# A change to a kernel

A Trainium2 kernel in raw Bass. Each change is traced through the code before it is run; then its result is given, and at the end why.

## The inputs

From the reference program:

~~~python
D_MODEL = 1024
BATCH = 1
SEQ = 512
DEPTH = 1
GRID_W = 64
CTX_LEN = 256
MIX_WIDTH = D_MODEL
HG_WIDTH = MIX_WIDTH // 2
HG_HEADS = 4
HG_KDIM = 128
HG_KEYS = HG_HEADS * HG_KDIM
HG_VDIM = HG_WIDTH // HG_HEADS
SC_WIDTH = MIX_WIDTH - HG_WIDTH
CONV_W = 3
CHUNK = 32
N_EXPERTS = 16
EC_CAPACITY = 2
EXPERT_DFF = 2 * D_MODEL
N_MOD = 6
EPS = 1e-6
IN_COLS = 3 * HG_KEYS + 2 * HG_WIDTH + 3 * SC_WIDTH
PLE_DIM = 256
NSA_HEADS = 8
NSA_GROUPS = 2
NSA_HPG = NSA_HEADS // NSA_GROUPS
HEAD_DIM = 64
CMP_LEN = 32
CMP_STRIDE = 16
CMP_HIDDEN = 256
SEL_LEN = 64
SEL_TOP = 16
WINDOW = 512
Q_BLOCK = 128
FORCE_SCORE = 1e4
CONV_CH = 512
CONV_WIDTH = 31
D_FF = 2816
FFN_CONV_WIDTH = 3
NEG = -1e30
NSA_Q = NSA_HEADS * HEAD_DIM
NSA_KV = 3 * 2 * NSA_GROUPS * HEAD_DIM
NSA_GATE = 3 * NSA_HEADS
CONV_IN = 2 * CONV_CH
MERGE = 2 * D_MODEL
N_IN = NSA_Q + NSA_KV + NSA_GATE + CONV_IN + MERGE
_drawn_inputs = setup_inputs
def setup_inputs(seed=0):
    out = dict(first_inputs(seed))
    for name, value in second_inputs(seed + 1).items():
        if name != "x":
            out[name + "_2"] = value
    return out
def setup_inputs(seed=0):
    import zlib
    import numpy as np
    out = dict(_drawn_inputs(seed))
    spreads = {}
    factors = {'ctx': 7.592,
     'c_ctx': 8.0,
     'norm_mix': 4.583,
     'norm_ffn': 7.118,
     'hg_norm': 8.0,
     'g_mix_2': 2.791,
     'cmp_pos_k_2': 24.063,
     'cmp_pos_v_2': 22.939,
     'conv_b_2': 4.027,
     'conv_ln_g_2': 2.899,
     'conv_ln_b_2': 8.0,
     'b_conv_out_2': 4.956,
     'ffn_conv_b_2': 4.112,
     'g_ple_2': 27.463}
    for name, (base, spread) in spreads.items():
        noise = np.random.default_rng([zlib.crc32(name.encode()), seed]).standard_normal(out[name].shape)
        drawn = base * np.exp(spread * noise) if base else spread * noise
        out[name] = jnp.asarray(drawn.astype(out[name].dtype))
    for name, factor in factors.items():
        out[name] = (out[name] * factor).astype(out[name].dtype)
    return out
~~~

## The kernel

This version passes the check below. Parts that the changes do not touch are left out, as marked.

~~~python
from contextlib import ExitStack
import concourse.bass as bass
from concourse import mybir
F32 = mybir.dt.float32
F32R = mybir.dt.float32r
I32 = mybir.dt.int32
ALU = mybir.AluOpType
ACT = mybir.ActivationFunctionType
AX = mybir.AxisListType
P = 128
T = 512
D = 1024
# ... lines 13 to 17 left out
SEMS = (
    "hi", "lo_v", "pe_gla",
    "pe_pre", "pe_ada", "pe_proj", "pe_scores", "pe_scan", "pe_inter", "pe_fill", "pe_mix", "pe_route", "pe_gather",
    "pe_up", "pe_down", "pe_comb", "pe_sq", "pe_z", "pe_cmp", "pe_att", "pe_val", "pe_mrg", "pe_ffn", "pe_ple", "pe_fin",
# ... lines 22 to 24 left out
    "a_fin1", "v_fin1", "v_norm", "u2h", "u2l_v", "a_z", "v_z", "taps", "a_cmp", "v_cmp", "a_att", "v_att", "g_att",
# ... lines 26 to 33 left out
def build_program(nc, I, out):
    ctx = ExitStack()
    with ctx:
# ... lines 37 to 43 left out
        def val(name, *key):
            return at.get((name, *key) if key else name, 1) if counting else at[(name, *key) if key else name]
# ... lines 46 to 53 left out
        low, high = lay("low", 0, M, F32), lay("high", M, NW - M, F32)
# ... lines 55 to 346 left out
        def sync(sp):
# ... lines 348 to 387 left out
                        sp.wait_ge(s["pe_proj"], val("pe_proj", "cgate", 1, 1))
                    sp.dma_start(ada_in[i], I["w_ada"][0][128 * k:128 * k + 128, 2048 + 1024 * q:3072 + 1024 * q]
                                 ).then_inc(s[f"g{i}"], 16)
            ada_pieces(0, 12)
            for c in range(2, N1 - 1):
                sp.wait_ge(s[freed(c - 2)[0]], val(*freed(c - 2)))
                load_chunk(c)
                if c < 5:
                    ada_pieces(*((12, 16), (16, 26), (26, 32))[c - 2])
            sp.wait_ge(s[freed(N1 - 3)[0]], val(*freed(N1 - 3)))
            load_chunk(N1 - 1)
            sp.wait_ge(s["pe_inter"], val("pe_inter", 1, 3))
            sp.wait_ge(s["a_fill"], val("a_fill"))
            sp.wait_ge(s["v_fill"], val("v_fill"))
            sp.wait_ge(s["g_y"], val("g_y"))
            for i in range(2):
                sp.dma_start(xres[:, 2 * i:2 * i + 2, :], x_v[:, 2 * i:2 * i + 2, :]).then_inc(s[f"x{i}"], 16)
            for n in range(NBLK):
                p, r = divmod(n, 24)
                e = 2 * p + r % 2
                if r < 16:
                    k = r % 8 // 2
                    src = I["w_up" if r > 7 else "w_gate"][0, e][256 * k:256 * k + 256, :]
                    src = src.rearrange("(p r) n -> p (r n)", p=P)
                else:
                    k = (r - 16) // 2
                    src = I["w_down"][0, e][512 * k:512 * k + 512, :].rearrange("(p r) n -> p (r n)", p=P)
                if n == 2:
                    sp.wait_ge(s["v_mix"], val("v_mix", "on", 3))
                    sp.wait_ge(s["pe_mix"], val("pe_mix", "xr", 3, 1))
                    sp.dma_start(once_x, src).then_inc(s["mx"], 16)
                    continue
                if n == 7:
                    sp.dma_start(once_y, src[:, 0:3072]).then_inc(s["my"], 16)
                    sp.dma_start(once_z, src[:, 3072:4096]).then_inc(s["my"], 16)
                    continue
                m = NTH[n]
                i = m % NSLOT
                if m >= NSLOT:
                    used = moe_used(RING[m - NSLOT])
                    sp.wait_ge(s[used[0]], val(*used))
                elif n == 3:
                    sp.wait_ge(s["pe_mix"], val("pe_mix", "res", 3))
                elif n == 5:
                    sp.wait_ge(s["pe_mix"], val("pe_mix", "res", 7))
                if n < NBLK - 4:
                    sp.dma_start(moe_slot[i], src).then_inc(s[f"m{i}"], 16)
                    continue
                sp.dma_start(moe_slot[i][:, 0:2048], src[:, 0:2048]).then_inc(s[f"m{i}"], 16)
                if r % 2:
                    for name, c0, c1 in (("mg", 2048, 4096),) if k == 2 else (("mh", 2048, 3072), ("mq", 3072, 4096)):
                        for e_ in range(2):
                            src = I["w_down"][0, 14 + e_][512 * k:512 * k + 512, :].rearrange("(p r) n -> p (r n)", p=P)
                            sp.dma_start(moe_slot[NTH[n - 1 + e_] % NSLOT][:, c0:c1], src[:, c0:c1]).then_inc(s[f"{name}{e_}"], 16)
            for c in range(N1, NC_):
                if c < N1 + 2:
                    sp.wait_ge(s["pe_down"], val("pe_down", 7, 1 + c - N1))
                elif c != CK1 + 1:
                    sp.wait_ge(s[freed(c - 2)[0]], val(*freed(c - 2)))
                if c == GA1:
                    sp.wait_ge(s["pe_val"], val("pe_val", 6))
                load_chunk(c)
                if c == UP:
                    sp.dma_start(ptok, I["p_2"][0, 0].rearrange("(t p) d -> p t d", p=P)).then_inc(s["ptok"], 16)
            o_v = out[0].rearrange("(t p) d -> p t d", p=P)
            for t in (0, 2, 1, 3):
                name = "v_fin" if t > 1 else "a_fin"
                sp.wait_ge(s[name], val(name, "o", t))
                sp.dma_start(o_v[:, t, :], OUTT[:, t, :]).then_inc(s["out"], 16)
            sp.wait_ge(s["out"], 64)
        def moe_used(n):
            p, r = divmod(n // 2, 12)
            return ("pe_down", p, r - 8) if r >= 8 else ("pe_up", p, r // 4, r % 4)
        def freed(c):
            fixed = {ZF: ("pe_proj", "cgate", 0, 1), VI: ("pe_proj", "vctx", 1), ZB: ("pe_proj", "sigb", 3),
                     QC: ("pe_proj", "q", 3), GC: ("pe_proj", "gtok", 3), GATEC: ("pe_fill", "c", 3),
                     VC_: ("pe_fill", "v", 3), GATEB: ("pe_fill", "b", 3), WO: ("pe_mix", "res", 3),
                     WO + 1: ("pe_mix", "res", 7), CG: ("pe_z", "cg"), CV: ("pe_z", "ci", 3), KV: ("pe_z", "ct", 0),
                     KVG: ("pe_z", "ct", 2), Q2: ("pe_z", "q2", 3), CK1: ("pe_cmp", "rows"), CK1 + 1: ("pe_cmp", "rows"),
                     WO2: ("pe_mrg", "ya", 7), GA1: ("pe_mrg", "ga", 3), GA1 + 1: ("pe_mrg", "ga", 7),
                     CO2: ("pe_mrg", "yb", 7), GB1: ("pe_mrg", "gb", 3), GB1 + 1: ("pe_mrg", "gb", 7),
                     WO3: ("pe_mrg", "wo", 3), WO3 + 1: ("pe_mrg", "wo", 7), PLE: ("pe_ple", "e", 7),
                     PG: ("pe_ple", "pg", 3), PG + 1: ("pe_ple", "pg", 7)}
            if c in fixed:
                return fixed[c]
            if c < DN:
                return ("pe_ffn", "fv", 2 * (c - UP) + 1)
            h, i = divmod(c - DN, 3)
            return ("pe_ffn", "dn", h, KD[i][0] + KD[i][1] - 1)
        def tensor(pe):
            turn = {"order": list(range(8)), "i": 0}
            free, ready = {}, set()
            def after(b):
                if b in free:
                    pe.wait_ge(s[free[b][0]], val(*free[b]))
            def take(key, *reader):
                b = turn["order"][turn["i"] % len(turn["order"])]
                turn["i"] += 1
                after(b)
                free[b], bank_of[key] = reader, b
                return banks[b]
            def claim(b, key, *reader):
                after(b)
                free[b], bank_of[key] = reader, b
                return banks[b]
            def hold(key, *reader):
                o = take(key, *reader)
                i_ = turn["i"] % len(turn["order"])
                turn["order"] = [x_ for x_ in turn["order"][i_:] + turn["order"][:i_] if x_ != bank_of[key]]
                turn["i"] = 0
                return o
            def let_go(key):
                i_ = turn["i"] % len(turn["order"])
                turn["order"] = turn["order"][i_:] + turn["order"][:i_] + [bank_of[key]]
                turn["i"] = 0
            def weights(c, k, nk):
                q = ((k + 1) * 4 - 1) // nk
                for i in (q - 1, q):
                    if i >= 0 and (c, i) not in ready:
                        ready.add((c, i))
                        pe.wait_ge(s["lo_v"], val("lo_v", c, i))
# ... lines 509 to 520 left out
            def project(o, c, j, xh, xl, nk=8, m=128, ks=None):
                wh, wl = tiles(c, nk)
                z = slice(128 * j, 128 * j + m)
                for k in ks or range(nk):
                    weights(c, k, nk)
                    ins = three(o, wh[:, k, z], wl[:, k, z], xh[:, k, :], xl[:, k, :], k == 0, k == nk - 1)
                return ins
            def project_tokens(o, c, t, xh, xl):
                wh, wl = tiles(c, 8)
                z = slice(128 * t, 128 * t + 128)
                for k in range(8):
                    weights(c, k, 8)
# ... lines 533 to 570 left out
            def ctx_gate(c, d):
                wh, wl = tiles(c, 8)
                for h2 in range(2):
                    o = take(("cg", d, h2), "a_proj", "cg", d, h2)
                    pe.wait_ge(s["v_proj"], val("v_proj", "hc"))
                    for hh in range(2):
                        z = slice(256 * h2 + 128 * hh, 256 * h2 + 128 * hh + 128)
                        for k in range(8):
                            weights(c, k, 8)
# ... lines 580 to 597 left out
            for k in range(8):
# ... lines 599 to 604 left out
                weights(ZF, k, 8)
# ... lines 606 to 660 left out
            def gla(d):
# ... lines 662 to 666 left out
                def scored(t):
                    o = take(("sc", d, t), "v_gla", "sc", d, t)
                    z = slice(128 * t, 128 * t + 128)
                    for h in range(4):
                        ins = pe.matmul(o[:, 128 * h:128 * h + 128], gE[:, h, z], gD[:, h, z], start=True, stop=True)
                    up(ins, "pe_scores", d, t)
                scored(0)
                for t in range(4):
                    if t < 3:
                        scored(t + 1)
# ... lines 677 to 724 left out
            def wout(c, os_, js, ks, first, last_, *ready_key):
                wh, wl = tiles(c, 8)
                for k in ks:
                    weights(c, k, 8)
# ... lines 729 to 923 left out
            def four(c, os_, gen, xh, xl, between=()):
                wh, wl = tiles(c, 8)
                for k in range(8):
                    weights(c, k, 8)
# ... lines 928 to 942 left out
            for k in range(8):
                weights(CG, k, 8)
# ... lines 945 to 966 left out
            def columns(c, c0, m, i):
                o = take(("ct", i), "a_z", "ct", i)
                wh, wl = tiles(c, 8)
                for k in range(8):
                    weights(c, k, 8)
# ... lines 972 to 979 left out
            def scores(un, n):
                i, br = un // 2, un % 2
                ts_ = ([0, 1], [2], [3])[n]
                os_ = [take(("s", un, g, n), "v_att", "s", un, g, ts_[-1]) for g in range(2)]
# ... lines 984 to 989 left out
                up(ins, "pe_att", "s", un, n)
# ... lines 991 to 1038 left out
            def compressed():
                pe.wait_ge(s["v_cmp"], val("v_cmp", "kc"))
                for b in range(2):
                    o = take(("pc", 1), "v_att", "pc", 3) if b else claim(1, ("pc", 0), "v_att", "pc", 1)
                    for t in (2 * b, 2 * b + 1):
                        for i in range(4):
                            o4 = o[:, 256 * (t % 2):256 * (t % 2) + 256].rearrange("p (g i c) -> p g i c", g=2, i=4)
                            ins = pe.matmul(o4[:, :, i, :], q2[:, i, 128 * t:128 * t + 128], KC, start=True, stop=True)
                    up(ins, "pe_att", "pc", b)
            def compressed_turned():
                for g in range(2):
                    name = "v_att" if g else "a_att"
                    o = take(("pcT", g), name, "pcT", g)
                    pe.wait_ge(s["v_att"], val("v_att", "pcn"))
                    up(turn_blocks(o, [pcs[:, t, 128 * g:128 * g + 128] for t in range(4)]), "pe_att", "pcT", g)
            def turned(un, g):
                Pb = scored_at(un)
                pe.wait_ge(s["g_att"], val("g_att", un, g, 3))
                for n, kts in enumerate(([0], [1], [2, 3])):
                    reader = "turned_v" if n == 1 else "turned_a"
                    o = take(("pT", un, g, n), reader, un, g, n)
                    blocks = [(kt, t) for kt in kts for t in range(kt, 4)]
                    up(turn_blocks(o, [Pb[:, 1280 * g + off[t] + 128 * kt:1280 * g + off[t] + 128 * kt + 128]
                                       for kt, t in blocks]), "pe_att", "pT", un, g, n)
            def compressed_values(i):
                pe.wait_ge(s["v_att"], val("v_att", "pcT", 1))
                pe.wait_ge(s["a_att"], val("a_att", "pcT", 0))
                pe.wait_ge(s["v_cmp"], val("v_cmp", "vc"))
                for g in range(2):
                    ins = pe.matmul(banks[i % 2][64 * g:64 * g + 64, :], VC[32 * i:32 * i + 32, g, :],
                                    pcT[32 * i:32 * i + 32, g, :], start=False, stop=False, skip_group_check=True)
                if i == 0:
                    up(ins, "pe_cmp", "values")
            def values(un):
                i, br = un // 2, un % 2
                Tb, ob = PTr[un % 2], (un // 2) % 2
                if br == 0:
                    after(ob)
                    free[ob] = ("ol", i)
                elif i:
                    compressed_values(i)
                for kt in range(4):
                    n = min(kt, 2)
                    reader = "turned_v" if n == 1 else "turned_a"
                    for g in range(2):
                        pe.wait_ge(s[reader], val(reader, un, g, n))
                        ins = pe.matmul(banks[ob][64 * g:64 * g + 64, 128 * kt:512], VS[:, br, kt, 64 * g:64 * g + 64],
                                        Tb[:, 1280 * g + offk[kt]:1280 * g + offk[kt] + 512 - 128 * kt],
                                        start=br == 0 and kt == 0, stop=False, skip_group_check=True)
                up(ins, "pe_val", un)
            hidden_rows()
            for un in range(8):
                turned(un, 0)
                if un == 0:
                    hidden_turned()
                    pe.wait_ge(s["a_z"], val("a_z", "q2", 3))
                if un == 1:
# ... lines 1096 to 1113 stand in the diff
            for d in range(8):
                wh, wl = tiles(WO2, 4)
                o = take(("ya", d), "a_mrg", "ya", d)
                z = slice(128 * d, 128 * d + 128)
                for i in range(4):
                    weights(WO2, i, 4)
                    pe.wait_ge(s["ol"], val("ol", i))
                    ins = three(o[:, :], wh[:, i, z], wl[:, i, z], OH[:, i, :], OL[:, i, :], i == 0, i == 3)
                up(ins, "pe_mrg", "ya", d)
            for d in range(8):
                c, j = GA1 + d // 4, d % 4
                o = take(("ga", d), "a_mrg", "ga", d)
                if d == 0:
                    for k in range(8):
                        u2_ready(2, k)
                up(project(o[:, :], c, j, U2H, U2L), "pe_mrg", "ga", d)
            for d in range(8):
                o = take(("gb", d), "a_mrg", "gb", d)
                up(project(o[:, :], GB1 + d // 4, d % 4, U2H, U2L), "pe_mrg", "gb", d)
                if d == 2:
                    o = take(("mu",), "v_mrg", "xc", 3)
                    pe.wait_ge(s["v_mrg"], val("v_mrg", "mean", 3))
                    up(pe.matmul(o[:, :], onesC, csq[:, 0, :], start=True, stop=True), "pe_mrg", "mu")
                if d == 4:
                    o = take(("var",), "a_mrg", "var")
                    pe.wait_ge(s["v_mrg"], val("v_mrg", "vs", 3))
                    up(pe.matmul(o[:, :], onesC, csq[:, 0, :], start=True, stop=True), "pe_mrg", "var")
            for d in range(8):
                wh, wl = tiles(CO2, 4)
                o = take(("yb", d), "v_mrg", "gy", d)
                z = slice(128 * d, 128 * d + 128)
                pe.wait_ge(s["v_mrg"], val("v_mrg", "cl"))
                for i in range(4):
                    weights(CO2, i, 4)
                    ins = three(o[:, :], wh[:, i, z], wl[:, i, z], CH[:, i, :], CL[:, i, :], i == 0, i == 3)
                up(ins, "pe_mrg", "yb", d)
            up(four(WO3, [take(("wo", d), "xt", "wo", d) for d in range(4)], 0, U2H, U2L), "pe_mrg", "wo", 3)
            for j in range(4):
                o = take(("wo", 4 + j), "xt", "wo", 4 + j)
                up(project(o[:, :], WO3 + 1, j, U2H, U2L), "pe_mrg", "wo", 4 + j)
            os_ = [take(("fg" if j < 2 else "fv", j % 2), "v_ffn", "sfg" if j < 2 else "sfv", j % 2) for j in range(4)]
            up(four(UP, os_, 3, V2H, V2L, ((square_sum, 3, "a_ffn", "ln"),)), "pe_ffn", "fv", 1)
            for c in range(1, 11):
                for j in range(2):
                    t = 2 * c + j
                    for n, part in enumerate(("fg", "fv")):
                        o = take((part, t), "v_ffn", "s" + part, t)
                        up(project(o[:, :], UP + c, 2 * n + j, V2H, V2L), "pe_ffn", part, t)
            for h in range(2):
                os_ = [take(("dn", 4 * h + j), "xt", "dn", 4 * h + j) for j in range(4)]
                for i, (k0, nk) in enumerate(KD):
                    c = DN + 3 * h + i
                    wh, wl = tiles(c, nk)
                    for k in range(nk):
                        kk = k0 + k
                        n = 22 * h + kk
                        xh, xl = gh[n % 4]
                        weights(c, k, nk)
# ... lines 1172 to 1219 left out
        def scalar(a):
# ... lines 1221 to 1460 left out
            for w_ in range(2):
                a.wait_ge(s["v_z"], val("v_z", "kcr", w_))
                for g in range(2):
                    for l2 in range(2):
                        ins = copy(kcat[w_][64 * l2:64 * l2 + 64, g, 0:512 - l2], ct[w_][64 * g:64 * g + 64, l2:512])
                up(ins, "a_z", "kcat", w_)
            def plain(i, m):
                a.wait_ge(s["pe_z"], val("pe_z", "ct", i))
                if i < 2:
                    a.wait_ge(s["a_z"], val("a_z", "kcat", i))
                up(copy(ct[i][0:m, :], bank("ct", i)[0:m, :]), "a_z", "ct", i)
            a_divide(a, KVG)
            plain(0, 128)
            a_divide(a, Q2)
            plain(1, 128)
            plain(2, 24)
            def queries(i):
                a.wait_ge(s["pe_z"], val("pe_z", "q2", i))
                up(a.activation(q2[:, i, :], bank("q2", i)[:, :], ACT.Copy, scale=0.125), "a_z", "q2", i)
            def exps(un, g):
                Pb, nm, su = scored_at(un), st[un % 4][:, 0:8], st[un % 4][:, 8:16]
                a.wait_ge(s["v_att"], val("v_att", "nm", un))
                for t in range(4):
                    o = Pb[:, 1280 * g + off[t]:1280 * g + off[t] + 128 * (t + 1)]
                    j = 4 * g + t
                    up(a.activation(o, o, ACT.Exp, bias=nm[:, j:j + 1], scale=rt[:, t:t + 1], accum_out=su[:, j:j + 1]),
                       "a_att", "s", un, g, t)
            def turned(un, g):
                for n, kt, m in ((0, 0, 4), (2, 2, 3)):
                    a.wait_ge(s["pe_att"], val("pe_att", "pT", un, g, n))
                    if un > 1:
                        a.wait_ge(s["pe_val"], val("pe_val", un - 2))
                    o = PTr[un % 2][:, 1280 * g + offk[kt]:1280 * g + offk[kt] + 128 * m]
                    up(copy(o, bank("pT", un, g, n)[:, 0:128 * m]), "turned_a", un, g, n)
            def high_output(i):
                a.wait_ge(s["pe_val"], val("pe_val", 2 * i + 1))
                if i == 0:
                    a.wait_ge(s["pe_cmp"], val("pe_cmp", "values"))
                up(copy(OH[:, i, :], banks[i % 2][:, :]), "oh", i)
            queries(0)
            a.wait_ge(s["v_z"], val("v_z", "tk", 2))
            up(a.activation(flat(GT), flat(GT), ACT.Sigmoid), "a_z", "gt")
            queries(1)
            exps(0, 0)
            queries(2)
            exps(0, 1)
            exps(1, 0)
            queries(3)
            exps(1, 1)
            exps(2, 0)
            a.wait_ge(s["pe_cmp"], val("pe_cmp", "rows"))
            up(a.activation(hrow, bank("cm")[:, 0:256], ACT.Gelu_apprx_tanh), "a_cmp", "rows")
            for un in range(8):
                turned(un, 0)
                if un == 0:
                    a.wait_ge(s["pe_cmp"], val("pe_cmp", "hid"))
# ... lines 1517 to 1535 stand in the diff
            for d in range(8):
                a.wait_ge(s["pe_mrg"], val("pe_mrg", "ya", d))
                up(copy(YAo[:, d, :], bank("ya", d)[:, :]), "a_mrg", "ya", d)
                if d == 1:
                    a_divide(a, GA1)
            for d in range(8):
                a.wait_ge(s["pe_mrg"], val("pe_mrg", "ga", d))
                if d > 1:
                    a.wait_ge(s["v_mrg"], val("v_mrg", "ga", d - 2))
                up(a.activation(ytmp[d % 2], bank("ga", d)[:, :], ACT.Sigmoid), "a_mrg", "ga", d)
                if d in (1, 5):
                    a_divide(a, GA1 + 1 if d == 1 else GB1)
            for d in range(8):
                a.wait_ge(s["pe_mrg"], val("pe_mrg", "gb", d))
                up(a.activation(YB[d], bank("gb", d)[:, :], ACT.Sigmoid), "a_mrg", "gb", d)
                if d == 1:
                    a_divide(a, GB1 + 1)
                if d == 3:
                    for j in range(4):
                        a.wait_ge(s["v_mrg"], val("v_mrg", "xc", j))
                        up(a.activation(csq[:, j, :], CO[:, j, :], ACT.Square), "a_mrg", "csq", j)
                if d == 4:
                    a.wait_ge(s["pe_mrg"], val("pe_mrg", "var"))
                    up(a.activation(rs2, bank("var")[:, :], ACT.Ln, bias=epst), "a_mrg", "var")
                    a.wait_ge(s["a_mrg"], val("a_mrg", "var"))
                    up(a.activation(rs2, rs2, ACT.Exp, scale=-0.5), "a_mrg", "rs2")
                    a_divide(a, CO2)
                    for j in range(4):
                        a.wait_ge(s["v_mrg"], val("v_mrg", "xn", j))
                        up(a.activation(CO[:, j, :], CO[:, j, :], ACT.Silu, scale=col["ln_g"][:, j:j + 1],
                                        bias=col["ln_b"][:, j:j + 1]), "a_mrg", "co", j)
                    a.wait_ge(s["a_mrg"], val("a_mrg", "co", 3))
                    up(copy(CH, CO), "a_mrg", "ch")
            for d in range(8):
                a.wait_ge(s["v_mrg"], val("v_mrg", "gm", d))
                up(copy(U2H[:, d, :], YAo[:, d, :]), "a_mrg", "m", d)
                if d < 4:
                    a_divide(a, WO3, [d])
            a_divide(a, WO3 + 1)
            def gained(gen, d, gain, name):
                a.wait_ge(s["xt"], val("xt", name, d))
                up(a.activation(V2H[:, d, :], XT[:, d, :], ACT.Copy, scale=gain[:, d:d + 1]), "u2h", gen, d)
            for d in range(8):
                gained(3, d, col["g_ffn"], "wo")
                square(3, d, ("wo", d))
                if d == 3:
                    a_divide(a, UP)
            a_divide(a, UP + 1)
            inverse_root(rstd3, 3, "a_ffn")
            def centre_tap(part, o, t, n):
                a.wait_ge(s["v_ffn"], val("v_ffn", "s" + part, t))
                if t > 1:
                    a.wait_ge(s["v_ffn"], val("v_ffn", "gf", t - 2))
                up(a.activation(o, scaled_up[part], ACT.Identity, scale=col["fcw2"][:, n:n + 1],
                                bias=col["fcb"][:, n:n + 1]), "a_ffn", part, t)
            def hidden_high(n):
# ... lines 1592 to 1654 left out
        def vector(v):
            def bank(*key):
                return banks[bank_of[key]] if key in bank_of else banks[0]
            def own_wait(name):
                v.wait_ge(s[name], max(1, so_far(name)))
# ... lines 1660 to 2091 left out
            def conv_taps(n):
                for _ in range(n):
                    j, s_ = divmod(tap[0], 31)
                    tap[0] += 1
                    if s_ == 0:
                        ins = v.tensor_scalar(CO[:, j, :], CI[:, j, :], cw2[:, 120 + j:121 + j], col["conv_b"][:, j:j + 1],
                                              ALU.mult, ALU.add)
                    else:
                        k = 4 * (30 - s_) + j
                        v.wait_ge(s["taps"], val("taps", j, s_ - 1))
                        ins = v.scalar_tensor_tensor(out=CO[:, j, s_:], in0=CI[:, j, :T - s_], scalar=cw2[:, k:k + 1],
                                                     in1=CO[:, j, s_:], op0=ALU.mult, op1=ALU.add)
                    up(ins, "taps", j, s_)
# ... lines 2105 to 2108 left out
            for j in range(4):
# ... lines 2110 to 2112 left out
                own_wait("v_z")
                up(v.tensor_tensor(CI[:, j, :], CI[:, j, :], CO[:, j, :], ALU.mult), "v_z", "cm", j)
                own_wait("v_z")
                if j:
                    conv_taps(3)
                if j == 1:
                    v_divide(v, KV)
            def to_tokens(i, o, m):
                v.wait_ge(s["pe_z"], val("pe_z", "tk", i))
                up(v.tensor_tensor(o, v3(bank("tk", i)[:, 0:4 * m], 4), rt.unsqueeze(2).to_broadcast([P, 4, m]), ALU.mult),
                   "v_z", "tk", i)
            def scaled(o, key, m=P):
                v.wait_ge(s["pe_z"], val("pe_z", *key))
                return v.tensor_tensor(o, bank(*key)[0:m, :], rr[0:m, :], ALU.mult)
            def key_rows(br):
                v.wait_ge(s["pe_z"], val("pe_z", "kz", br))
                up(v.tensor_tensor(KR[:, br, :], bank("kz", br)[:, :], rr, ALU.mult), "v_z", "kz", br)
            up(scaled(ct[0], ("kcat", 0)), "v_z", "kcr", 0)
            conv_taps(4)
            up(scaled(ct[1], ("kcat", 1)), "v_z", "kcr", 1)
            conv_taps(5)
            key_rows(0)
            v_divide(v, KVG)
            v.wait_ge(s["a_z"], val("a_z", "kcat", 1))
            v.wait_ge(s["v_z"], val("v_z", "pad"))
            for w_, pos in enumerate((col["pos_k"], col["pos_v"])):
                for m in range(16):
                    ins = v.tensor_scalar(RB[w_][:, m, :, 0:31], kcat[w_][:, :, 2 * m:2 * m + 481:16], pos[:, m:m + 1], None,
                                          ALU.add)
                up(ins, "v_z", "rb", w_)
            conv_taps(3)
            key_rows(1)
            to_tokens(0, VS[:, 0, :, :], 128)
            conv_taps(6)
            v_divide(v, Q2)
            conv_taps(4)
            to_tokens(1, VS[:, 1, :, :], 128)
            to_tokens(2, GT, 24)
            conv_taps(8)
            def scored(un, n):
                Pb, nm = scored_at(un), st[un % 4][:, 0:8]
                v.wait_ge(s["pe_att"], val("pe_att", "s", un, n))
                if un > 3 and n == 0:
                    v.wait_ge(s["pe_att"], val("pe_att", "pT", un - 4, 1, 2))
                for g in range(2):
                    for t in ([0, 1], [2], [3])[n]:
                        N, c0, j = 128 * (t + 1), 128 * (t == 1), 4 * g + t
                        o = Pb[:, 1280 * g + off[t]:1280 * g + off[t] + N]
                        up(v.tensor_tensor_reduce(o, bank("s", un, g, n)[:, c0:c0 + N], causal[:, 512 - N:512], 1.0, -3e38,
                                                  ALU.add, ALU.max, nm[:, j:j + 1]), "v_att", "s", un, g, t)
            def shifts(un):
                nm = v3(st[un % 4][:, 0:8], 2)
                own_wait("v_att")
                up(v.tensor_tensor(nm, nm, nrt.unsqueeze(1).to_broadcast([P, 2, 4]), ALU.mult), "v_att", "nm", un)
            def weights(un, g):
                su, ri = st[un % 4][:, 8:16], st[un % 4][:, 16:24]
# ... lines 2169 to 2182 stand in the diff
                own_wait("v_att")
                up(v.tensor_tensor(pj, pj, mx.unsqueeze(2).to_broadcast([P, 32, 32]), ALU.subtract), "v_att", "pcs")
            def compressed_weights():
                v.wait_ge(s["a_att"], val("a_att", "pc"))
                up(v.tensor_reduce(sm, pj, AX.X, ALU.add), "v_att", "psm")
                own_wait("v_att")
                up(v.tensor_scalar(sm, sm, 1e-30, None, ALU.max), "v_att", "psg")
                own_wait("v_att")
                up(v.reciprocal(sm, sm), "v_att", "psr")
                own_wait("v_att")
                v.wait_ge(s["a_z"], val("a_z", "gt"))
                up(v.tensor_tensor(v3(sm, 4), v3(sm, 4), GT[:, :, 0:8], ALU.mult), "v_att", "pst")
                own_wait("v_att")
                up(v.tensor_tensor(pj, pj, sm.unsqueeze(2).to_broadcast([P, 32, 32]), ALU.mult), "v_att", "pcn")
            def turned(un, g):
                v.wait_ge(s["pe_att"], val("pe_att", "pT", un, g, 1))
                if un > 1:
                    v.wait_ge(s["pe_val"], val("pe_val", un - 2))
                o = PTr[un % 2][:, 1280 * g + offk[1]:1280 * g + offk[1] + 384]
                up(v.tensor_copy(o, bank("pT", un, g, 1)[:, 0:384]), "turned_v", un, g, 1)
            def low_output(i):
                v.wait_ge(s["oh"], val("oh", i))
                up(v.tensor_tensor(OL[:, i, :], banks[i % 2][:, :], OH[:, i, :].bitcast(F32), ALU.subtract), "ol", i)
            for un in range(3):
# ... lines 2207 to 2225 stand in the diff
                if un == 0:
                    v.wait_ge(s["pe_cmp"], val("pe_cmp", "o"))
                    for g in range(2):
                        ins = v.tensor_copy(KC[64 * g:64 * g + 64, g, :], bank("cmo")[64 * g:64 * g + 64, 0:32])
                    up(ins, "v_cmp", "kc")
# ... lines 2231 to 2256 stand in the diff
                normed(2, d, gain12, rr)
                if d:
                    normed_rest(2, d - 1)
            normed_rest(2, 7)
            conv_taps(3)
            v_divide(v, GA1)
            conv_taps(13)
            for d in range(8):
                v.wait_ge(s["a_mrg"], val("a_mrg", "ga", d))
                up(v.tensor_tensor(YAo[:, d, :], YAo[:, d, :], ytmp[d % 2], ALU.mult), "v_mrg", "ga", d)
                if d in (1, 5):
                    v_divide(v, GA1 + 1 if d == 1 else GB1)
                conv_taps(3 if d < 7 else 2)
            conv_taps(124 - tap[0])
            v.wait_ge(s["taps"], val("taps", 3, 30))
            for j in range(1, 4):
                up(v.tensor_tensor(csq[:, 0, :], CO[:, 0, :] if j == 1 else csq[:, 0, :], CO[:, j, :], ALU.add), "v_mrg", "mean", j)
                own_wait("v_mrg")
            v_divide(v, GB1 + 1)
            v.wait_ge(s["pe_mrg"], val("pe_mrg", "mu"))
            for j in range(4):
                up(v.tensor_tensor(CO[:, j, :], CO[:, j, :], bank("mu")[:, :], ALU.subtract), "v_mrg", "xc", j)
            for j in range(1, 4):
                v.wait_ge(s["a_mrg"], val("a_mrg", "csq", j))
                if j > 1:
                    own_wait("v_mrg")
                up(v.tensor_tensor(csq[:, 0, :], csq[:, 0, :], csq[:, j, :], ALU.add), "v_mrg", "vs", j)
            v.wait_ge(s["a_fin1"], val("a_fin1", "r1"))
            for d in range(8):
                up(v.scalar_tensor_tensor(out=XT[:, d, :], in0=XT[:, d, :], scalar=col["norm_final"][:, d:d + 1], in1=r1,
                                          op0=ALU.mult, op1=ALU.mult), "v_z", "x2", d)
            v.wait_ge(s["a_mrg"], val("a_mrg", "rs2"))
            for j in range(4):
                up(v.tensor_tensor(CO[:, j, :], CO[:, j, :], rs2, ALU.mult), "v_mrg", "xn", j)
            v_divide(v, CO2)
            v.wait_ge(s["a_mrg"], val("a_mrg", "ch"))
            up(v.tensor_tensor(CL, CO, CH.bitcast(F32), ALU.subtract), "v_mrg", "cl")
            def merged_rest(d):
                v.wait_ge(s["a_mrg"], val("a_mrg", "m", d))
                up(v.tensor_tensor(U2L[:, d, :], YAo[:, d, :], U2H[:, d, :].bitcast(F32), ALU.subtract), "v_mrg", "ml", d)
            for d in range(8):
                v.wait_ge(s["pe_mrg"], val("pe_mrg", "yb", d))
                up(v.scalar_tensor_tensor(out=YB[d], in0=bank("yb", d)[:, :], scalar=col["b_co"][:, d:d + 1], in1=YB[d],
                                          op0=ALU.add, op1=ALU.mult), "v_mrg", "gy", d)
                own_wait("v_mrg")
                up(v.tensor_tensor(YAo[:, d, :], YAo[:, d, :], YB[d], ALU.add), "v_mrg", "gm", d)
                if d:
                    merged_rest(d - 1)
                if d in (1, 2, 3, 4):
                    v_divide(v, WO3, [d - 1])
            merged_rest(7)
            v_divide(v, WO3 + 1)
            def gained(gen, d, gain):
                v.wait_ge(s["u2h"], val("u2h", gen, d))
                up(v.scalar_tensor_tensor(out=V2L[:, d, :], in0=XT[:, d, :], scalar=gain[:, d:d + 1],
                                          in1=V2H[:, d, :].bitcast(F32), op0=ALU.mult, op1=ALU.subtract), "u2l_v", gen, d)
# ... lines 2313 to 2428 left out
        def gpsimd(g):
# ... lines 2430 to 2469 left out
            def weights(un, g_):
                Pb, ri = scored_at(un), st[un % 4][:, 16:24]
                i, br = un // 2, un % 2
                g.wait_ge(s["v_att"], val("v_att", "ri", un, g_))
                if un == 0:
                    g.wait_ge(s["a_z"], val("a_z", "gt"))
                for t in range(4):
                    o = Pb[:, 1280 * g_ + off[t]:1280 * g_ + off[t] + 128 * (t + 1)]
                    j, gi = 4 * g_ + t, 8 * (1 + br) + 4 * g_ + i
                    up(g.tensor_scalar(o, o, ri[:, j:j + 1], GT[:, t, gi:gi + 1], ALU.mult, ALU.mult), "g_att", un, g_, t)
            for un in range(8):
                weights(un, 0)
                weights(un, 1)
# ... lines 2483 to 2514 left out
~~~

## The check

Each version is built for the chip and then run in the instruction-level simulator with its race detector on. The run must end, and the outputs must be finite and agree with the reference within bounds. A version can fail by a data race, a semaphore race, a deadlock, NaN or inf, wrong values, a read of memory that it has not written, or a refusal by the build. The simulator fills memory that was never written with NaN and refuses most reads of bytes that still belong to an earlier tile.

## Change 1, to the kernel above

~~~diff
--- before.py
+++ after.py
@@ -1096,18 +1096,17 @@
                     compressed()
                 if un < 5:
                     scores(un + 3, 0)
+                if un:
+                    values(un - 1)
+                if un == 4:
+                    compressed_values(0)
                 turned(un, 1)
                 if un == 0:
                     second_layer()
-                if un == 2:
+                if un == 3:
                     compressed_turned()
                 if un < 5:
                     scores(un + 3, 1)
-                if un:
-                    values(un - 1)
-                if un == 3:
-                    compressed_values(0)
-                if un < 5:
                     scores(un + 3, 2)
             values(7)
             turn["order"], turn["i"] = list(range(8)), 0
@@ -1517,19 +1516,19 @@
                     up(copy(HID.rearrange("p h w g n -> p (h w g n)"), bank("cmT")[:, 0:256]), "a_cmp", "hid")
                 elif un < 6:
                     exps(un + 2, 0)
-                if un == 1:
+                if un == 2:
                     a.wait_ge(s["v_att"], val("v_att", "pcs"))
                     up(a.activation(flat(pcs), flat(pcs), ACT.Exp), "a_att", "pc")
                 turned(un, 1)
-                if un == 2:
+                if un == 3:
                     a.wait_ge(s["pe_att"], val("pe_att", "pcT", 0))
                     up(copy(pcT[:, 0, :], bank("pcT", 0)[:, :]), "a_att", "pcT", 0)
                 if un < 6:
                     exps(un + 2, 1)
                 if un in (2, 3, 4, 5):
                     a_divide(a, WO2, [un - 2])
-                if un in (3, 4, 6):
-                    high_output(un // 2 - 1)
+                if un in (4, 5, 6):
+                    high_output(un - 4)
             high_output(3)
             for d in range(8):
                 normed(2, d)
@@ -2169,14 +2168,15 @@
                 v.wait_ge(s["a_att"], val("a_att", "s", un, g, 3))
                 up(v.reciprocal(ri[:, 4 * g:4 * g + 4], su[:, 4 * g:4 * g + 4]), "v_att", "ri", un, g)
             pj = pcs.rearrange("p t (j c) -> p (t j) c", j=8)
-            def compressed():
+            def compressed_logits():
                 for t in range(4):
                     v.wait_ge(s["pe_att"], val("pe_att", "pc", t // 2))
                     b = bank("pc", t // 2)[:, 256 * (t % 2):256 * (t % 2) + 256]
                     up(v.scalar_tensor_tensor(out=v3(pcs[:, t, :], 8), in0=v3(b, 8), scalar=rt[:, t:t + 1],
                                               in1=cmask[:, t, :].unsqueeze(1).to_broadcast([P, 8, 32]),
                                               op0=ALU.mult, op1=ALU.add), "v_att", "pc", t)
-                own_wait("v_att")
+            def compressed():
+                v.wait_ge(s["v_att"], val("v_att", "pc", 3))
                 up(v.tensor_reduce(mx, pj, AX.X, ALU.max), "v_att", "pcm")
                 own_wait("v_att")
                 up(v.tensor_scalar(mx, mx, NEG / 10, None, ALU.max), "v_att", "pcg")
@@ -2207,19 +2207,20 @@
                 for n in range(3):
                     scored(un, n)
                 shifts(un)
+                if un:
+                    weights(un - 1, 0)
+                    weights(un - 1, 1)
                 if un < 2:
                     conv_taps(4)
-                    weights(un, 0)
-                    weights(un, 1)
             conv_taps(2)
             for un in range(8):
                 turned(un, 0)
+                if un == 1:
+                    compressed_logits()
+                if un < 5:
+                    scored(un + 3, 0)
                 if un > 1:
                     conv_taps(1)
-                if un < 5:
-                    scored(un + 3, 0)
-                if un == 1:
-                    compressed()
                 if un < 6:
                     weights(un + 2, 0)
                 turned(un, 1)
@@ -2231,26 +2232,25 @@
                     for i in range(4):
                         ins = v.tensor_copy(flat(VC[32 * i:32 * i + 32, :, :]), bank("cmo")[0:32, 128:256])
                     up(ins, "v_cmp", "vc")
-                if un > 1:
-                    conv_taps(1)
                 if un < 5:
                     scored(un + 3, 1)
+                    scored(un + 3, 2)
+                    shifts(un + 3)
                 if un == 1:
+                    compressed()
+                if un == 2:
                     compressed_weights()
-                if un == 2:
+                if un == 3:
                     v.wait_ge(s["pe_att"], val("pe_att", "pcT", 1))
                     up(v.tensor_copy(pcT[:, 1, :], bank("pcT", 1)[:, :]), "v_att", "pcT", 1)
-                if un < 5:
-                    scored(un + 3, 2)
-                    shifts(un + 3)
                 if un < 6:
                     weights(un + 2, 1)
-                if un in (3, 4, 6):
-                    low_output(un // 2 - 1)
+                if un in (4, 5, 6):
+                    low_output(un - 4)
                 if un > 3:
                     v_divide(v, WO2, [un - 4])
                 if un > 1:
-                    conv_taps(2 if un < 4 else 1 if un < 5 else 3)
+                    conv_taps(2 if un < 5 else 4)
             low_output(3)
             v.wait_ge(s["pe_val"], val("pe_val", 7))
             for d in range(8):
~~~

### Trace

1. The diff in order.
 - PE hunk: `values(un - 1)` moves ahead of `turned(un, 1)`. `compressed_values(0)` goes from trip 3 to trip 4, and `compressed_turned()` from 2 to 3. `scores(un + 3, 2)` now directly follows `scores(un + 3, 1)`. Touched: the PSUM ring, banks 0/1, pe_att, pe_val, pe_cmp.
 - Scalar hunk: the Exp over pcs goes from trip 1 to 2, the pcT[0] copy from 2 to 3, and `high_output` 0, 1, 2 from trips 3, 4, 6 to 4, 5, 6.
 - Vector hunk a: `compressed` is split, and one `own_wait` becomes a wait on ("pc", 3).
 - Vector hunk b: pre-loop `weights(0)` and `weights(1)` come one trip later; `compressed_logits` runs before `scored(un + 3, 0)`.
 - Vector hunk c: scored 1, scored 2 and shifts are grouped; `compressed` follows them in trip 1, `compressed_weights` is in trip 2, pcT[1] in trip 3, `low_output` in 4, 5, 6; tap counts change.

2. Pre-loop. Vector now runs scored(0), shifts(0), 4 taps; scored(1), shifts(1), weights(0,*), 4 taps; scored(2), shifts(2), weights(1,*), 2 taps. Weights(1,1) waits for a_att ("s",1,1,3), from `exps(1, 1)`, behind `queries(3)`. The old order waited on the same exps before scored(2), so less is demanded now. Trip 0 then calls weights(2,0), supplied by `exps(2, 0)`, which needs only nm 2. GpSimd weights(0) gets ri 0 before PE `turned(0, 0)` needs g_att. No cycle in the printed code.

3. Does the late ri or su meet a reuse of `st[un % 4]`? scored(4,0) writes nm in st[0]; vector has already waited for `exps(0, 1)` in weights(0,1). exps(4,*) rewrites su only after nm 4, a later v_att count than ri 0. weights(4,0) rewrites ri in trip 2, but scored(4,0) in trip 1 waited on `val("pe_att", "pT", un - 4, 1, 2)`, which follows g_att (0,1,3). For un = 7: exps(3,1) was awaited in vector trip 1, scored(7,0) runs in trip 4. All three fields are ordered.

4. Trip 1. PE: pT(1,0), pc 0 in bank 1 by `claim(1, ...)`, pc 1 in a ring bank, s(4,0), values(0), pT(1,1), s(4,1), s(4,2). Vector: turned(1,0), logits, scored(4,0), weights(3,0), turned(1,1), scored(4,1), scored(4,2), shifts(4), compressed, weights(3,1). KC is signalled in vector trip 0. values(0) needs turned_a/turned_v of un 0, all issued in trip 0. Scalar gives exps(3,0) before turned(1,1), and exps(3,1) after it. nm 3 came in vector trip 0. It moves.

5. Can a bank `take` close a cycle? The initial ring order is in left-out lines; six banks (all but 0 and 1) is the working assumption. Number the takes from trip 1: pT 0-2, pc 3, s0 4-5, pT 6-8, s1 9-10, s2 11-12. Take 9 reuses the pc bank with reader ("pc",3). Vector issues that in `compressed_logits`, ahead of scored(4,1), so no cycle. Trip 2: 13-15 wait on takes 7-9; 16-17 on 10-11, all read in vector or scalar trip 1. Take 18 waits on 12, reader scored(4,2), also trip 1. Trip 3: pcT takes are 33 and 34, waiting on 27 (turned_a 3,0,2) and 28 (scored(6,0)), both before anything that needs pcT. s2 takes 37-38 wait on turned of (3,1). Trip 4's 39-40 wait on the pcT copies, reached once s(6,1) and s(6,2) are out, which precede them on PE. No loop closes.

6. The softmax chain. `v.wait_ge(s["v_att"], val("v_att", "pc", 3))` covers the four writes to pcs before the max reduce reads pj. v_att is raised on vector alone, so a count names one point. Later steps keep `own_wait`. "pcs" is raised in vector trip 1; scalar takes it in trip 2 after exps(4,0), whose nm 4 precedes "pcs". "pc" on a_att then releases vector `compressed_weights` at trip 2, which stands behind scored(5,2), issued by PE in its trip 2. "pcn" releases PE `compressed_turned` in trip 3. Scalar's and vector's pcT copies in trip 3 each follow work PE has supplied: `turned(3, 1)` on scalar, scored(6,1) and scored(6,2) on vector.

7. Is pcT ready for its first reader? In trip 4 values(3) has br 1 and i 1, so it calls `compressed_values(1)`, which waits on pcT 1, pcT 0 and vc. All come in trip 3 or earlier. Moving the copies to trip 3 still precedes this reader.

8. Banks 0 and 1. values(0) starts and clears bank 0; values(1) adds; values(2), values(3) use bank 1, where `after(1)` awaits ("pc",1). `compressed_values(0)` in trip 4 adds into bank 0 with start=False, and no start has struck bank 0 since values(0). The two g outputs sit at partitions 0-63 and 64-127, separate quadrants, so the clear rule of the Trainium skill's PSUM page (bank times written quadrants) leaves them apart. values(4) in PE trip 5 has `after(0)`, i.e. ol 0. Were low_output(0) later than trip 4, PE would stall before pT(5,1); it is in trip 4.

9. Does trip 4 itself reach it? Scalar: turned(4,1) needs pT(4,1), issued after compressed_values(0); exps(6,1) needs nm 6 from vector trip 3; then high_output(0), waiting on pe_val 1 and `pe_cmp "values"`, already issued. Vector: scored(7,1), scored(7,2), shifts(7), weights(6,1), low_output(0) after oh 0. All are supplied. Trip 5: high_output(1) needs pe_val 3, issued in PE trip 4. Trip 6: high_output(2) needs pe_val 5, which PE issues before pT(6,1). values(6) in trip 7 needs ol 1, done in vector trip 5. Output 3 follows values(7), and it waits on ol 1 only through bank 1.

10. PSUM reads in these trips: scalar reads bank 0 for oh 0, vector reads it after `oh`, PE rewrites after `ol`. The three are serial, so no bank collision. The same holds for bank 1.

11. PTr reuse. `turned(un, *)` waits on pe_val un-2; PE issues values(un-2) in trip un-1. Earlier values only helps. Scalar turned(2,0) waits on pe_val 0, issued in PE trip 1. Closed.

12. Taps. Old loop: 4,4,3,5,5,5 = 26. New loop: 3,3,3,5,5,5 = 24. Pre-loop stays 10. `conv_taps(124 - tap[0])` takes up the missing two, and CO is read only after `val("taps", 3, 30)`. Each tap but the first of each `j` keeps its wait on the preceding one.

13. Lifetimes. pcs is live one trip longer, until PE trip 3, and pcT starts one trip later. Where these, mx and sm are placed is in left-out lines, as are `a_divide`'s waits for WO2 pieces in trips 2-5. The printed chunk loads from WO2 on are gated by `freed` and, for GA1, by pe_val 6, which follows the reads of pcs; WO2's own placement cannot be settled. This is the residual risk.

14. Weighing. No printed wait names a later event in a circle, and each moved read keeps its producer's wait. The riskiest new access is the late accumulation of `compressed_values(0)` into bank 0, closed by the `pe_cmp "values"` wait in `high_output` and by ol 0 before values(4). The forecast is a pass, with doubt left for unseen memory overlays and the assumed ring order.

Verdict before the run: it passes the check (chance of passing: 82 in 100).

### Result

The version failed with a data race.

~~~text
RaceCondition: Single-core race (core 0)
WRITE(f_0_4096) without proper synchronization with prior op READ(low) which is PE instruction #4669, but this WRITE is only synchronized with PE instructions through #4668. The current op is SDMA packets on HWDGE queue of SP (qSPDynamicHW) engines 0,1,2,3,4,5,6,7,8,9,10,11,12,13,14,15 (#298 on engine 0).
Prior Instruction I-11574 :  PE Matmult wait:S[s_turned_a]>=27 out=[dt.float32@bank4_set:[[512, 128], [1, 128]]] in=[dt.float32@low_set+16384:[[24832, 128], [1, 128]], dt.float32@low_set+1280:[[24832, 128], [1, 128]]] start_tensor_calc=True stop_tensor_calc=True is_transpose=True tile_size=(128, 128) tile_position=(0, 0) 
Current Instruction I-593 :  SP DMACopy wait:S[s_pe_val]>=7 out=[dt.float32@f_0_4096_set:[[4096, 128], [512, 8], [1, 512]]] in=[dt.float32@in_w_in_2_dram_set+2328:[[4376, 128], [560128, 8], [1, 512]]] queue=qSPDynamicHW mode=Copy oob_is_err=True cce_op=AluOpType.bypass single_packet=False ant_dge_precooked=True  update:S[s_w0]+=16
~~~

## Trying a fix

SP's load of chunk GA1, waiting for `pe_val` 7, overwrites bytes of `low` that PE transpose #4669 reads; the wait covers PE only through #4668. Count 7 is `val("pe_val", 6)`. The transpose waits for `turned_a` 27, which is (6, 1, 0): four per unit, 24 + 3. With likely six ring banks it opens `turned(7, 1)`, reading unit 7's scores, likely at `low+1280`. Moving `values(un - 1)` ahead of `turned(un, 1)` made `pe_val` 6 precede those transposes; formerly it followed them. SP needs a signal after the last transpose of unit 7, `("pe_att", "pT", 7, 1, 2)`. It also follows `values(6)`, and keeps the new PE order, while `pe_val` 7 would be later than needed. The other printed `pe_val` waits guard PTr, outputs or the end.

~~~diff
--- before.py
+++ after.py
@@ -446,5 +446,5 @@
                     sp.wait_ge(s[freed(c - 2)[0]], val(*freed(c - 2)))
                 if c == GA1:
-                    sp.wait_ge(s["pe_val"], val("pe_val", 6))
+                    sp.wait_ge(s["pe_att"], val("pe_att", "pT", 7, 1, 2))
                 load_chunk(c)
                 if c == UP:
~~~

The new count is raised by the last PE transpose that reads the scores, so the GA1 load follows every such read and also `values(6)`, as in the passing kernel. `turned(7, 1)` needs nothing from GA1, so no cycle appears, and all `pe_att` increments come from PE in order. The remaining risk is a second race in overlays of left-out buffers, since pcs and pcT now live later. Chance of passing: 88 in 100.

The patched version passed the check.

The run confirms that the order was missing at the `GA1` load and that no further fault shows in this check; the patched version was not run on a chip. The patch cures the fault and keeps the change whole, giving up only a start of that load before `turned(7, 1)` ends. In the cause, "`pe_val` 7 would be later than needed" must mean `val("pe_val", 7)`, which is count 8; count 7 is the failing wait. The six banks and the place of the scores in `low` rest on left-out lines. No other printed place needs mending.

## Why change 1 failed

A DMA that overwrites bytes which another engine's compute reads needs a wait whose signal comes after every such read, whether or not the reader raises it: the detector's message and the code bear this out. In the kernel before the change, `turned(7, 1)` ran before `values(6)`, and PE matmuls complete in program order (the Trainium skill's TensorE page), so one count covered both. The chip has no other order between SP's DMA and PE, so transposes could read weights there; whether the timing hits is not run.

The trace in hindsight. Step 13 went wrong. It says the loads are gated by `freed` "and, for GA1, by pe_val 6, which follows the reads of pcs", and goes on to leave as doubts the placement of WO2 and of the buffers in left-out lines. It tested the gate against `pcs` only and took it as sufficient, never asking which other reads the old order had put before that count.

Step 11 noted that `values` now comes earlier and said "Earlier values only helps". That holds for waiters on PTr reuse, but not for SP, which relied on the count coming late.

The printed code pointed there: the gate is a special case for `GA1`. In trip 7 only `turned(7, 1)` crossed `values(6)`, and it reads `Pb = scored_at(un)`. The overlap of that buffer with the chunk is in left-out lines, but the lost ordering was visible. Step 14's "each moved read keeps its producer's wait" checks producers and leaves out the later overwriter. It also names the late `compressed_values(0)` as the riskiest new access; the access that raced was a load that the diff does not touch.

To carry over. When a signalling block moves earlier in an engine's queue, list every wait on that semaphore, on the DMA queues too, and check whether the waiter overwrites bytes that the work now overtaken by the signal reads or writes, or reads bytes that this work writes. Where it does, it needs a signal that still comes after that work.
